# A change to a kernel

A Trainium2 kernel in raw Bass. Each change is traced through the code before it is run; then its result is given, and at the end why.

## The inputs

From the reference program:

~~~python
D_MODEL = 1024
BATCH = 1
SEQ = 512
DEPTH = 2
N_A_LAYERS = DEPTH // 2
N_B_LAYERS = DEPTH - N_A_LAYERS
FOX_HEADS = 16
FOX_HEAD_DIM = D_MODEL // FOX_HEADS
FOX_WIDTH = FOX_HEADS * FOX_HEAD_DIM
FOX_IN_COLS = 3 * FOX_WIDTH + FOX_HEADS
MLA_HEADS = 8
QK_NOPE_DIM = 128
QK_ROPE_DIM = 64
V_HEAD_DIM = 128
Q_LORA_RANK = 384
KV_LORA_RANK = 256
ROPE_BASE = 10000.0
D_FF = 4 * D_MODEL
Q_BLOCK = 128
EPS = 1e-6
DEPTH_2 = 1
N_BRANCH = 4
MIX = D_MODEL // 4
ML_HEADS = 4
ML_DH = MIX // ML_HEADS
ML_CHUNK = 64
GLA_HEADS = 4
GLA_DH = MIX // GLA_HEADS
GLA_RANK = 16
GLA_TAU = 16.0
GLA_CHUNK = 16
CONF_WIDTH = 31
SC_WIDTH = 3
FFN_WIDTH = 3
FFN_HIDDEN = ((8 * D_MODEL // 3 + 255) // 256) * 256
IN_WIDTH = sum(w for _, w in IN_SPLITS)
_drawn_inputs = setup_inputs
def setup_inputs(seed=0):
    out = dict(first_inputs(seed))
    for name, value in second_inputs(seed + 1).items():
        if name != "x":
            out[name + "_2"] = value
    return out
def setup_inputs(seed=0):
    import zlib
    import numpy as np
    out = dict(_drawn_inputs(seed))
    spreads = {}
    factors = {'norm_mix_g': 3.139,
     'kv_norm_g': 8.0,
     'mla_kv_a_norm_g': 7.94,
     'mla_q_a_norm_g': 8.0,
     'tm_post_g_2': 3.706,
     'cm_pre_g_2': 2.943,
     'cm_post_g_2': 4.022,
     'ml_i_bias_2': 64.0,
     'ml_f_bias_2': 51.592,
     'ml_norm_g_2': 8.0,
     'gla_a_bias_2': 6.506,
     'gla_norm_g_2': 8.0,
     'conf_dw_b_2': 8.0,
     'conf_ln_g_2': 8.0,
     'conf_ln_b_2': 44.5,
     'conf_out_b_2': 30.17,
     'merge_gate_b_2': 8.0}
    for name, (base, spread) in spreads.items():
        noise = np.random.default_rng([zlib.crc32(name.encode()), seed]).standard_normal(out[name].shape)
        drawn = base * np.exp(spread * noise) if base else spread * noise
        out[name] = __import__('jax').numpy.asarray(drawn.astype(out[name].dtype))
    for name, factor in factors.items():
        out[name] = (out[name] * factor).astype(out[name].dtype)
    return out
~~~

## The kernel

This version passes the check below. Parts that the changes do not touch are left out, as marked.

~~~python
from contextlib import ExitStack
import numpy as np
import concourse.bass as bass
from concourse import mybir
F32 = mybir.dt.float32
F32R = mybir.dt.float32r
BF16 = mybir.dt.bfloat16
I32 = mybir.dt.int32
ACT = mybir.ActivationFunctionType
ALU = mybir.AluOpType
AX_X = mybir.AxisListType.X
P = 128
T = 512
D = 1024
KT = D // P
PANEL = KT * P
# ... lines 17 to 47 left out
BRANCHES = 4
# ... lines 49 to 60 left out
PANEL0, at = {}, 0
for _name, _n in RUNS:
    PANEL0[_name] = at
    at += _n
N_PANELS = at
W_O_AT, EARLY_AT = (0, 1, 2, 3, 6, 7, 10, 11), (4, 5, 8, 9)
# ... lines 67 to 83 left out
N_VEC = at
# ... lines 85 to 96 left out
        for part in range(3):
# ... lines 98 to 131 left out
    for part in (conf, sc, ml, gla):
# ... lines 133 to 144 left out
    first = np.cumsum((0,) + FFN2_CHUNKS)
# ... lines 146 to 203 left out
class Steps:
    def __init__(self, sem):
        self.sem, self.count, self.moved = sem, 0, 0
    def mark(self, ins):
        ins.then_inc(self.sem, 1)
        self.count += 1
        return self.moved + self.count
# ... lines 211 to 217 left out
def program(nc, d, out, crow):
    with ExitStack() as ctx:
        def sb(name, shape, dt=F32):
            return ctx.enter_context(nc.sbuf_tensor(name, shape, dt))
        def sem(name):
            return ctx.enter_context(nc.semaphore(name))
        x = sb("x", [P, KT, T])
        b_hi = [sb(f"b_hi{i}", [P, KT, T], F32R) for i in range(3)]
        with nc.sbuf_tensor("early", [P, KT, T], F32) as early:
            pass
        b_lo = [sb(f"b_lo{i}", [P, KT, T], F32R) for i in (2, 0, 1)]
        b_lo = [b_lo[1], b_lo[2], b_lo[0]]
        w_raw = [sb(f"w_raw{i}", [P, PANEL]) for i in range(2)]
        w_hi = [sb(f"w_hi{i}", [P, PANEL], F32R) for i in range(2)]
        w_lo = [sb(f"w_lo{i}", [P, PANEL], F32R) for i in range(2)]
        vec = sb("vec", [P, N_VEC])
# ... lines 234 to 241 left out
        bank = [ctx.enter_context(nc.psum_tensor(f"bank{i}", [P, T], F32)) for i in range(8)]
        acc = bank[0:2]
# ... lines 244 to 316 left out
        merged = [ar(5), ar(6)]
# ... lines 318 to 327 left out
        def gate_at(j, m, b):
            return early_gate[BRANCHES * j + b] if isinstance(j, int) and j < 2 else gate[m][b]
# ... lines 330 to 335 left out
        early_hi, early_lo = ([b[1][:, 2 * p:2 * p + 2, :].rearrange("p a t -> p (a t)") for p in range(EARLY_W)]
                              for b in (b_hi, b_lo))
        narrow_hi, narrow_lo = ([e[1][:, h * PANEL // 2:(h + 1) * PANEL // 2] for h in range(2)] for e in (early_hi, early_lo))
        up_bank = acc + s_bank[0:2]
        hid_a, hid_v = ar(8), ar(9)
        ml_s_std = ar(31)
        rmin, rsum, rinv = small[:, 0:8], small[:, 8:16], small[:, 16:24]
        P_AT = [P * i * (i + 1) // 2 for i in range(QB)]
        FOX_PARTS = (((3, 0),), ((2, 0), (0, 3 * P)), ((1, 0),))
        TURNS = ((0,), (1, 3), (2,))
        T_AT = [0, P * QB, 2 * P * QB, P * (2 * QB - 1)]
        const_in, vec_in, rope_in = sem("const_in"), sem("vec_in"), sem("rope_in")
# ... lines 348 to 353 stand in the diff
        prep_hi, prep_lo = sem("prep_hi"), sem("prep_lo")
        norm_sum, norm_rstd, root_ln = sem("norm_sum"), sem("norm_rstd"), sem("root_ln")
        f_mm, f_abs, f_ln, f_cum = (sem(n) for n in ("f_mm", "f_abs", "f_ln", "f_cum"))
        crow_out, ones_set = sem("crow_out"), sem("ones_set")
        crow_in = [sem("crow_in0"), sem("crow_in1")]
# ... lines 359 to 366 left out
        dve_step = sem("dve_step")
# ... lines 368 to 391 left out
        gate_early, gate_done, branch_read, merge_out, merge_hi, merge_lo = (
            sem(n) for n in ("gate_early", "gate_done", "branch_read", "merge_out", "merge_hi", "merge_lo"))
# ... lines 394 to 398 left out
        TILE0, before = {}, 0
# ... lines 400 to 402 left out
        FREE0 = dict(TILE0, w_o=TILE0["mix_in"], ffn2=TILE0["mix_in"] + KT)
# ... lines 404 to 413 left out
        HID0 = {"ff_a": 0, "ff_b": FF_CHUNKS * KT, "ffn2": 2 * FF_CHUNKS * KT}
        HID_AT = [sum(FFN2_CHUNKS[:c]) for c in range(len(FFN2_CHUNKS))]
        FFN2_STEPS, first = [], 0
# ... lines 417 to 419 left out
        wflat = d["wstream"]
        block = ctx.enter_context(nc.Block())
        def load_x(eng, i):
            w = KT * T // X_PARTS
            eng.dma_start(x[:].rearrange("p k t -> p (k t)")[:, i * w:(i + 1) * w], d["xT"][:, i * w:(i + 1) * w])\
# ... lines 425 to 438 stand in the diff
            def load_run(first, n):
                assert first % 2 == 0 and n % 2 == 0
                with sp.Fori(first // 2, (first + n) // 2) as half:
                    for s in range(2):
                        load(s, 2 * half + s, (2 * half + s) * (P * PANEL), PANEL)
            n_ada, ada0 = 6 * KT, PANEL0["ff_a"] + KT
            load_run(2, ada0 - 2)
            sp.wait_ge(s_ready, 3 * FOX_HEADS)
            with sp.Fori(0, n_ada // 2) as half:
                for s in range(2):
                    load(s, 2 * half + (ada0 + s), (2 * half + (ada0 + s)) * (P * PANEL), PANEL)
                    sp.wait_ge(ada_done, 2 * half + s)
                    sp.dma_start(ada_w[s], d["ada"][bass.ds((2 * half + s) * P, P), :]).then_inc(ada_in[s], 16)
            load_run(ada0 + n_ada, PANEL0["mla"] - ada0 - n_ada)
            base = PANEL0["mla"] * P * PANEL
            with sp.Fori(0, MLA_HEADS) as h:
                load(0, 2 * h + PANEL0["mla"], h * (P * (Q_COLS + KV_COLS)) + base, Q_COLS)
                load(1, 2 * h + (PANEL0["mla"] + 1), h * (P * (Q_COLS + KV_COLS)) + (base + P * Q_COLS), KV_COLS)
            base += MLA_HEADS * P * (Q_COLS + KV_COLS)
            with sp.Fori(0, (PANEL0["mix_in"] - PANEL0["mla_out"]) // 2) as half:
                for s in range(2):
                    load(s, 2 * half + (PANEL0["mla_out"] + s), (2 * half + s) * (P * PANEL) + base, PANEL)
# ... lines 461 to 473 left out
            with sp.Fori(0, KT) as k:
                sp.wait_ge(x_done, k + (2 * KT + 1))
                sp.dma_start(out[:, bass.ds(k * T, T)], x[:, bass.ds(k, 1), :].rearrange("p a t -> p (a t)"))\
                  .then_inc(out_done, 16)
            sp.wait_ge(out_done, 16 * KT)
        @block.gpsimd
        def _(pool):
# ... lines 481 to 498 left out
            pool.dma_start(rope, d["rope"]).then_inc(rope_in, 16)
            pool.dma_start(fold_t[:, 0:P], d["fold"]).then_inc(rope_in, 16)
            pool.wait_ge(hid_lo, HID0["ffn2"])
# ... lines 502 to 515 left out
        def _(pe):
            def products(dst, slot, n, rhs_hi, rhs_lo, at, step, width=P, before_k=None):
                for k in range(n):
                    if before_k is not None:
                        before_k(k)
                    c = at + k * step
                    whi, wlo = w_hi[slot][:, c:c + width], w_lo[slot][:, c:c + width]
                    nc.tensor.matmul(dst, whi, rhs_hi(k), start=(k == 0), stop=False)
                    nc.tensor.matmul(dst, whi, rhs_lo(k), start=False, stop=False)
                    last = nc.tensor.matmul(dst, wlo, rhs_hi(k), start=False, stop=(k == n - 1))
                return last
            def panel_ready(g):
                pe.wait_ge(w_lo_done, g + 1)
# ... lines 529 to 531 left out
            def tile(g, t, slot, buf, n=KT, before_k=None, free=None):
                panel_ready(g)
                bank_free(t if free is None else free)
                products(acc[slot][:], slot, n, lambda k: b_hi[buf][:, k, :],
                         lambda k: b_lo[buf][:, k, :], 0, P, before_k=before_k).then_inc(mm_done, 1)
            def begin(run, s, buf, k0, k1):
# ... lines 538 to 547 left out
                if k1 == KT:
                    last.then_inc(mm_done, 1)
# ... lines 550 to 561 left out
            def ready_k(base):
                return lambda k: pe.wait_ge(prep_lo, base + k + 1)
            def sum_squares(norm, prepared, squares=ssum):
                pe.wait_ge(prep_lo, prepared)
# ... lines 566 to 618 left out
            def fox_tile(g, slot, before_k=None):
                tile(g, g, slot, 0, before_k=before_k)
            def forget_gates():
                pe.wait_ge(const_in, 16 * N_CONST)
# ... lines 623 to 630 left out
            def pair_logits(a, m, part):
                if not (isinstance(a, int) and a == 0 and part == 0):
                    pe.wait_ge(row_min, 6 * a + (2 * part - 1))
# ... lines 634 to 645 left out
            def pair_context(a, vm, c_end):
                pe.wait_ge(t_free, c_end)
                for kb in range(QB):
                    w = T - P * kb
                    for h in range(2):
                        rows = slice(FOX_DH * h, FOX_DH * (h + 1))
# ... lines 652 to 659 left out
                    pe.wait_ge(p_ready, 2 * a + (h + 1))
                    turn_free(c + i)
                    turn_unit(pair_probs[m][h], u, (bank + i) % 2).then_inc(t_ready, 1)
            def fox_step(pp, m, attend=True, late=True, start=False):
# ... lines 664 to 672 stand in the diff
                    turn_pair(p - 2, m, ((0, 2), (1, 0)), c, o)
                if attend:
                    pe.wait_ge(acc_free, 3 * p - 1)
                    pair_logits(p - 1, o, 0)
                    turn_values(3 * p - 1, c + 2 if late else 0, o if late else 0)
                fox_tile(3 * p + 1, o)
# ... lines 679 to 686 left out
                fox_tile(3 * p + 2, m)
# ... lines 688 to 715 left out
            def ffn(run, buf, hid, norm):
                for i, (what, c) in enumerate(FF_ORDER):
                    if what == "u":
                        segment(run, i * KT, KT, buf,
                                lead=(lambda: sum_squares(norm, PREP0[norm] + KT)) if i == 0 else None,
                                before_k=ready_k(PREP0[norm]) if i == 0 else None)
                    else:
                        first = HID0[run] + c * KT
                        segment(run, i * KT, KT, hid[c % 2],
                                before_k=lambda k, first=first: pe.wait_ge(hid_lo, first + k + 1))
# ... lines 726 to 732 left out
            def rope_keys():
                pe.wait_ge(acc_free, t0 + QKT + KVKT + 1)
                pe.wait_ge(rope_in, 32)
                nc.tensor.matmul(s_bank[0][:], fold_t[:, 0:P], kr_raw, start=True, stop=True).then_inc(kr_mm, 1)
            def mla_step(h, m, project=True, attend=True, late=True):
# ... lines 738 to 742 left out
                if project:
                    panel_ready(g)
                    for i, at in enumerate((0, NOPE)):
                        bank_free(t + i)
                        products(acc[i][:], 0, QKT, lambda k: b_hi[2][:, k, :], lambda k: b_lo[2][:, k, :],
                                 at, NOPE + 2 * ROPE).then_inc(mm_done, 1)
# ... lines 749 to 756 left out
                if project:
                    panel_ready(g + 1)
                    for i, at in enumerate((0, NOPE)):
                        bank_free(t + 2 + i)
                        products(acc[i][:], 1, KVKT, lambda k: b_hi[2][:, QKT + k, :],
                                 lambda k: b_lo[2][:, QKT + k, :], at, NOPE + VDIM).then_inc(mm_done, 1)
# ... lines 763 to 776 left out
            pe.wait_ge(acc_free, TILE0["mla_out"] - 1)
# ... lines 778 to 792 left out
            for f in range(KT):
# ... lines 794 to 802 left out
                if f % (KT // 2) == KT // 2 - 1:
                    last.then_inc(mm_done, 1)
                last = nc.tensor.matmul(acc[0][:], early_hi[0][:, w], b_lo[0][:, f, :], start=False, stop=(f == KT - 1),
                                        skip_group_check=True)
            last.then_inc(mm_done, 1)
            pe.wait_ge(x_sum, KT + 2)
            sum_squares("final", PREP0["final"] + KT)
            def mix_tile(i, slot):
# ... lines 811 to 813 left out
                products(acc[slot][:], slot, KT, lambda k: b_hi[0][:, k, :], lambda k: b_lo[0][:, k, :], 0, P)\
                    .then_inc(mm_done, 1)
# ... lines 816 to 832 left out
            def feature_sum(src, ready, count, done):
                pe.wait_ge(ready, count)
# ... lines 835 to 1007 left out
            def branch_tiles(j, m):
                panel_ready(5 * j + (g0 + (BRANCHES if isinstance(j, int) and j == KT - 1 else 2 * BRANCHES)))
                for b in range(BRANCHES):
# ... lines 1011 to 1013 left out
                    else:
                        pe.wait_ge(branch_read, 4 * j + (b - 3))
                    products(branch_bank[b][:], m, 2, lambda k: b_hi[1][:, 2 * b + k, :], lambda k: b_lo[1][:, 2 * b + k, :],
                             2 * b * P, P).then_inc(mm_done, 1)
# ... lines 1018 to 1028 left out
            pe.wait_ge(branch_read, BRANCHES * (KT - 1) + 1)
            for j in range(KT):
                tile(PANEL0["w_o"] + W_O_AT[j], TILE0["w_o"] + j, j % 2, 2,
                     before_k=(lambda k: pe.wait_ge(merge_lo, k + 1)) if j == 0 else None, free=FREE0["w_o"] + j)
# ... lines 1033 to 1036 left out
            def first_hidden():
# ... lines 1038 to 1046 left out
                def third(p, f):
                    ins = nc.tensor.matmul(up_bank[p][:], early_hi[p][:, f * P:(f + 1) * P], b_lo[0][:, f, :], start=False,
                                           stop=(f == KT - 1), skip_group_check=True)
                    if f == KT - 1:
                        ins.then_inc(mm_done, 1)
# ... lines 1052 to 1063 left out
                for s in range(2):
                    panel_ready(g0 + EARLY_W + s)
                    pe.wait_ge(acc_free, f0 + s + 1)
                    products(acc[s][:], s, KT, lambda k: b_hi[0][:, k, :], lambda k: b_lo[0][:, k, :], 0, P).then_inc(mm_done, 1)
                with pe.Fori(EARLY_W // 2 + 1, FFN2_CHUNKS[0]) as half:
                    for s in range(2):
                        tile(2 * half + (g0 + s), 2 * half + (TILE0["ffn2"] + s), s, 0, free=2 * half + (f0 + s))
            for what, c, first in FFN2_STEPS:
# ... lines 1072 to 1076 left out
                else:
                    segment("ffn2", first, KT, 1 + c % 2, depth=n,
                            before_k=lambda k, at=at: pe.wait_ge(hid_lo, at + k + 1))
            sum_squares("ffn_y", PREP0["ffn_y"] + KT)
        @block.scalar
        def _(act):
            def split(half, slot, width, used, to=None):
                act.wait_ge(w_in[slot], 16 * half + 16)
                if used is not None:
                    act.wait_ge(mm_done, used)
                to = w_hi[slot][:, 0:width] if to is None else to
                nc.scalar.activation(to, w_raw[slot][:, 0:width], ACT.Copy).then_inc(w_hi_done, 1)
# ... lines 1089 to 1114 left out
            def prepare(np, src, tile_free, k, s, gain, dst, width=D):
                if tile_free is not None:
                    act.wait_ge(acc_free, tile_free)
                if not (isinstance(np, int) and np < 2):
                    act.wait_ge(prep_lo, np - 1)
                for buf, at, g in zip(dst[0], dst[1], gain):
                    g_col = vec[:, bass.ds(k + VEC[g], 1)]
                    act.activation(b_hi[buf][:, bass.ds(k + at, 1), :].rearrange("p a t -> p (a t)"), src, ACT.Copy,
# ... lines 1123 to 1129 left out
            def inverse_root(dst, mean, bias, done):
                act.wait_ge(root_ln, roots.mark(act.activation(dst, mean, ACT.Ln, bias=bias)))
                act.activation(dst, dst, ACT.Exp, scale=-0.5).then_inc(done, 1)
            def root(norm, dst=rstd, bias=eps):
                act.wait_ge(norm_sum, NORM[norm] + 1)
                inverse_root(dst, c_bank[:], bias, norm_rstd)
            def ready_root():
                act.preload_act_table_set("natural_log_exp_and_others")
            for i in range(X_PARTS):
                load_x(act, i)
            ready_root()
            act.wait_ge(vec_in, 16)
            for k in range(KT):
# ... lines 1143 to 1150 stand in the diff
                if k >= 2:
                    act.wait_ge(start_sum, k - 1)
                act.activation(sq[k % 2], x[:, k, :], ACT.Square).then_inc(start_sq, 1)
                if k == 3:
                    split(0, 1, PANEL, None)
# ... lines 1156 to 1167 left out
            def read_probs(n, m, c, par):
                if not (isinstance(n, int) and n < 2):
                    act.wait_ge(pv_done, n - 1)
                for u, (at, w) in enumerate(((0, T), (T, T), (2 * T, T // 2))):
                    act.wait_ge(t_ready, c + (u + 1))
                    act.activation(probs_t[m][:, at:at + w], t_bank[(par + u) % 2][:, 0:w], ACT.Copy).then_inc(t_free, 1)
            def read_values(m, c, par):
                act.wait_ge(t_ready, c + 1)
                act.activation(v_tok[m], t_bank[par][:], ACT.Copy).then_inc(t_free, 1)
# ... lines 1177 to 1180 left out
            def pair_exponentials(a, m, part):
                for h in range(2):
                    act.wait_ge(row_min, 6 * a + (2 * part + h + 1))
# ... lines 1184 to 1188 left out
            def read_pair(a, units, c, bank):
                for i, (h, u) in enumerate(units):
# ... lines 1191 to 1194 left out
                    act.activation(probs_t[h][:, at:at + w], t_bank[(bank + i) % 2][:, 0:w], ACT.Copy).then_inc(t_free, 1)
# ... lines 1196 to 1245 left out
            def ffn(run, hid, before, norm, last_mid):
                for i, (what, c) in enumerate(FF_ORDER):
                    t0 = TILE0[run] + i * KT
                    def square(j, s, t0=t0, c=c):
# ... lines 1250 to 1255 left out
                        act.activation(b_hi[hid[c % 2]][:, bass.ds(j, 1), :].rearrange("p a t -> p (a t)"), ff_s[s],
                                       ACT.Copy).then_inc(sq_hi, 1)
# ... lines 1258 to 1330 left out
            def squares_of(norm, src, ready, count):
                def mid(j, s):
                    act.wait_ge(prep_lo, j + (PREP0[norm] - 1))
# ... lines 1334 to 1389 left out
            def conf_high():
# ... lines 1391 to 1394 left out
                for i in range(2):
                    act.wait_ge(ln_act, i + 1)
                    act.activation(b_hi[1][:, 4 + i, :], conf_u[i], ACT.Copy).then_inc(ln_hi, 1)
            def short_high():
                for j in range(2):
                    act.wait_ge(sc_out, j + 1)
                    act.activation(b_hi[1][:, 6 + j, :], sc_u[j], ACT.Copy).then_inc(sc_hi, 1)
            def values_read(first, dst, src):
                for i in range(2):
                    act.wait_ge(v_turned, first + i + 1)
                    act.activation(dst[i], src[i][:], ACT.Copy).then_inc(v_read, 1)
# ... lines 1406 to 1442 left out
            def high(i, src):
                act.wait_ge(head_out, i + 1)
                act.activation(b_hi[1][:, i, :], src, ACT.Copy).then_inc(head_hi, 1)
# ... lines 1446 to 1490 left out
            def keys_read(c):
                act.wait_ge(kd_turned, c + 1)
                act.activation(gla_b[c], s_bank[2][:], ACT.Copy).then_inc(kd_read, 1)
# ... lines 1494 to 1505 left out
            def gate_kept(n):
                act.wait_ge(mm_done, t0 + n + 1)
# ... lines 1508 to 1544 left out
            def gate_of(j, m, b):
                early = isinstance(j, int) and j < 2
                bank = s_bank[(BRANCHES * j + b) % 2] if early else gate_bank[b]
                act.wait_ge(mm_done, 8 * j + (t0 + b - 3))
                if not early:
                    act.wait_ge(branch_read, 4 * j + (b - 7))
                act.activation(gate_at(j, m, b), bank[:], ACT.Sigmoid,
                               bias=vec[:, bass.ds(j + (VEC["gate_b"] + b * KT), 1)]).then_inc(gate_done, 1)
            def merged_high(j, m):
# ... lines 1554 to 1559 stand in the diff
                act.wait_ge(x_done, KT)
                act.activation(sq_x[m], x_tile(k), ACT.Square).then_inc(res_sq, 1)
            def merge_tile(j, jj, m):
                for p, used in enumerate((-8, -4, -3, -2, -1)):
                    i = 5 * m + p - 1
                    split(5 * jj + (half0 + i // 2), i % 2, PANEL, 8 * j + (t0 + used))
# ... lines 1566 to 1569 left out
                    if p == 2:
                        x_squares(j - 2, m)
            gate_of(1, 1, 2)
            gate_of(1, 1, 3)
            merge_tile(2, 1, 0)
            merge_tile(3, 1, 1)
            with act.Fori(2, KT // 2) as jj:
# ... lines 1577 to 1585 stand in the diff
                act.wait_ge(prep_lo, j + (PREP0["mix_y"] - 1))
                act.wait_ge(mm_done, j + (TILE0["w_o"] + 1))
                act.activation(sq[s], acc[s][:], ACT.Square).then_inc(prep_hi, 1)
                act.activation(ar(y_at + j), acc[s][:], ACT.Copy, scale=gain).then_inc(u_out, 1)
# ... lines 1590 to 1605 stand in the diff
            early_split(0)
            mixed(1)
            early_split(1)
            w_o_split(4, t0 + 3)
            mixed(2)
            w_o_split(5, t0 + 4)
# ... lines 1612 to 1614 left out
            w_o_split(6, t0 + 5)
            mixed(4)
            w_o_split(7, t0 + 6)
            mixed(5)
            mixed(6)
            split(up0 + 2, 0, PANEL, t0 + 7)
            mixed(7)
            root("mix_y")
            split(up0 + 2, 1, PANEL, t0 + 8)
# ... lines 1624 to 1630 left out
            for what, c, first in FFN2_STEPS:
# ... lines 1632 to 1634 left out
                if what == "u":
                    def tap(j, is_v, t0=t0, hid_j=hid0 - HID0["ffn2"], last=2 * HID_T, bank=acc):
                        act.wait_ge(mm_done, 2 * j + (t0 + is_v + 1))
                        w_at = VEC["ffn_w"] + 2 * last + is_v * HID_T + hid_j
                        if not (isinstance(j, int) and j == 0 and hid_j == 0):
                            act.wait_ge(hid_lo if is_v else hid_out, j + (hid_j + (HID0["ffn2"] if is_v else 0)))
                        act.activation(hid_v if is_v else hid_a, bank[is_v][:], ACT.Copy,
                                       scale=vec[:, bass.ds(j + w_at, 1)]).then_inc(tap_last, 1)
# ... lines 1643 to 1690 left out
        def _(dve):
            steps = Steps(dve_step)
            def own(ins):
                dve.wait_ge(dve_step, steps.mark(ins))
            def split(half, slot, width=PANEL, early=None):
                dve.wait_ge(w_hi_done, 2 * half + (slot + 1))
                lo, hi = (w_lo[slot][:, 0:width], w_hi[slot][:, 0:width]) if early is None else early
                dve.tensor_tensor(lo, w_raw[slot][:, 0:width], hi.bitcast(F32), ALU.subtract).then_inc(w_lo_done, 1)
# ... lines 1699 to 1735 left out
            def clear(squares=ssum):
                own(dve.memset(squares, 0.0))
            def prepare(np, src, k, s, gain, dst, squares=ssum):
                dve.wait_ge(prep_hi, np + 1)
                for buf, at, g in zip(dst[0], dst[1], gain):
                    g_col = vec[:, bass.ds(k + VEC[g], 1)]
                    dve.scalar_tensor_tensor(b_tile(b_lo[buf], k + at), src, g_col,
                                             b_tile(b_hi[buf], k + at).bitcast(F32), ALU.mult, ALU.subtract)
                if not (isinstance(np, int) and np == 0):
                    dve.wait_ge(prep_lo, np)
                dve.tensor_tensor(squares, squares, sq[s], ALU.add).then_inc(prep_lo, 1)
            def prepare_x(norm, gain, dst):
                return lambda j, s: prepare(j + PREP0[norm], x_tile(j), j, s, gain, dst)
            def root_set(norm):
                dve.wait_ge(norm_rstd, NORM[norm] + 1)
            def add_to_x(t0):
                def evac(j, s):
                    dve.wait_ge(mm_done, j + (t0 + 1))
                    dve.tensor_tensor(x_tile(j), acc[s][:], x_tile(j), ALU.add).then_inc(acc_free, 1)
                return evac
            dve.wait_ge(vec_in, 16)
            clear()
            for k in range(KT):
                if k % (KT // X_PARTS) == 0:
                    dve.wait_ge(x_in[k // (KT // X_PARTS)], 16)
# ... lines 1761 to 1768 stand in the diff
            dve.wait_ge(ws_hi_done, 1)
            dve.tensor_tensor(ws_lo, ws_raw, ws_hi.bitcast(F32), ALU.subtract).then_inc(ws_lo_done, 1)
            for k in range(KT):
                dve.wait_ge(start_sq, k + 1)
                if k:
                    dve.wait_ge(start_sum, k)
                dve.tensor_tensor(ssum, ssum, sq[k % 2], ALU.add).then_inc(start_sum, 1)
# ... lines 1776 to 1787 left out
            def normalise(n, m):
                dve.wait_ge(p_exp, 3 * n + 3)
                own(dve.reciprocal(rinv[:, 4 * m:4 * m + 4], rsum[:, 4 * m:4 * m + 4]))
                for qb in range(QB):
                    part = probs[m][:, P_AT[qb]:P_AT[qb] + P * (qb + 1)]
# ... lines 1793 to 1804 left out
            def sum_forget_gates():
# ... lines 1806 to 1809 left out
                dve.tensor_tensor_scan(z, fz[1], a, 0.0, ALU.mult, ALU.add).then_inc(f_cum, 1)
            def pair_rows(dst, t, slot, scale):
                dve.wait_ge(mm_done, t + 1)
                dve.scalar_tensor_tensor(dst, acc[slot][:], scale, rstd, ALU.mult, ALU.mult).then_inc(acc_free, 1)
            def pair_minima(a, m, part):
                for h in range(2):
                    dve.wait_ge(s_ready, 6 * a + (2 * part + h + 1))
# ... lines 1817 to 1824 left out
            def pair_normalise(a, m, h):
                dve.wait_ge(p_exp, 6 * a + (h + 5))
                own(dve.reciprocal(rinv[:, 4 * h:4 * h + 4], rsum[:, 4 * h:4 * h + 4]))
                for qb in range(QB):
                    part = pair_probs[m][h][:, P_AT[qb]:P_AT[qb] + P * (qb + 1)]
                    last = dve.tensor_scalar(part, part, rinv[:, 4 * h + qb:4 * h + qb + 1], None, ALU.mult)
                last.then_inc(p_ready, 1)
            def fox_step(pp, m, attend=True, late=True):
# ... lines 1833 to 1858 left out
                dve.wait_ge(mm_done, 3 * p + 3)
                if attend:
                    dve.wait_ge(t_ready, 7 * p - 8 if late else 1)
                dve.tensor_tensor(v_t, acc[m][:], rstd, ALU.mult).then_inc(acc_free, 1)
# ... lines 1863 to 1883 left out
            def conditions():
                dve.wait_ge(ada_done, 6 * KT)
                own(dve.tensor_tensor(mod[:], mod[:], vec[:, VEC["ada_b"]:VEC["ada_b"] + 6 * KT], ALU.add))
                for i, gain, plus in ((1, "tm_pre_g", 1.0), (2, "tm_post_g", 0.0), (4, "cm_pre_g", 1.0), (5, "cm_post_g", 0.0)):
                    part = mod[:, i * KT:(i + 1) * KT]
                    last = dve.scalar_tensor_tensor(part, part, plus, vec[:, VEC[gain]:VEC[gain] + KT], ALU.add, ALU.mult)
                own(last)
                part = mod[:, KT:2 * KT]
                dve.tensor_tensor(part, part, vec[:, VEC["final_g"]:VEC["final_g"] + KT], ALU.mult).then_inc(mod_ready, 1)
            def ffn(run, hid, evac, post, norm, last_post, beside):
                for i, (what, c) in enumerate(FF_ORDER):
                    t0 = TILE0[run] + i * KT
                    def relu(j, s, t0=t0, c=c):
                        n = j + (HID0[run] + c * KT)
                        dve.wait_ge(mm_done, j + (t0 + 1))
                        if not (isinstance(n, int) and n < 2):
                            dve.wait_ge(ff_sq, n - 1)
                        dve.scalar_tensor_tensor(ff_t[s], acc[s][:], 0.0, rstd, ALU.max, ALU.mult).then_inc(acc_free, 1)
                    def low(j, s, c=c):
                        n = j + (HID0[run] + c * KT)
                        dve.wait_ge(sq_hi, n + 1)
                        dve.tensor_tensor(b_tile(b_lo[hid[c % 2]], j), ff_s[s],
                                          b_tile(b_hi[hid[c % 2]], j).bitcast(F32), ALU.subtract).then_inc(hid_lo, 1)
# ... lines 1907 to 1948 left out
            def low_tile(i):
                dve.wait_ge(mm_done, t0 + i + 1)
                dve.tensor_tensor(low[i], acc[i % 2][:], rstd, ALU.mult).then_inc(acc_free, 1)
# ... lines 1952 to 2087 left out
            def short(i):
# ... lines 2089 to 2093 left out
                for tap in range(1, SC_W):
                    ins = dve.scalar_tensor_tensor(sc_u[i], sc_pad[:, at + tap:at + tap + T], col("sc_w", 2 * tap + i),
# ... lines 2096 to 2110 left out
            def long_taps(first, turns, tap0):
                with dve.Fori(0, turns) as half:
                    steps.enter(half, 4 * TAPS)
                    for s in range(2):
                        split(half + (half0 + first // 2), s)
                        for t in range(TAPS):
                            for i in range(2):
                                dve.wait_ge(dve_step, steps.moved + steps.count - 1)
# ... lines 2119 to 2172 left out
            def head_low(i, src):
                dve.wait_ge(head_hi, i + 1)
                dve.tensor_tensor(b_lo[1][:, i, :], src, b_hi[1][:, i, :].bitcast(F32), ALU.subtract).then_inc(head_lo, 1)
# ... lines 2176 to 2195 left out
            dve.wait_ge(dve_step, steps.count)
# ... lines 2197 to 2260 left out
            half0, t0 = PANEL0["merge"] // 2, TILE0["merge"]
            def branches(j, m):
                for b in range(BRANCHES):
                    g = gate_at(j, m, b)
                    ahead = BRANCHES * (1 if isinstance(j, int) and j == KT - 1 else 2)
                    dve.wait_ge(mm_done, 8 * j + (t0 + ahead + b + 1))
                    dve.wait_ge(gate_done, 4 * j + (b + 1))
                    if b == 2:
                        bias = vec[:, bass.ds(j + VEC["conf_out_b"], 1)]
                        ins = dve.scalar_tensor_tensor(g, branch_bank[b][:], bias, g, ALU.add, ALU.mult)
# ... lines 2271 to 2281 stand in the diff
                dve.tensor_tensor(b_tile(b_lo[2], j), merged[m], b_tile(b_hi[2], j).bitcast(F32), ALU.subtract)\
                   .then_inc(merge_lo, 1)
            def x_sums(k, m):
                dve.wait_ge(res_sq, k + 1)
                if isinstance(k, int) and k == 0:
                    dve.tensor_copy(ssum_x, sq_x[m]).then_inc(res_sum, 1)
                else:
                    dve.wait_ge(res_sum, k)
                    dve.tensor_tensor(ssum_x, ssum_x, sq_x[m], ALU.add).then_inc(res_sum, 1)
            def merge_tile(j, jj, m):
                for p in range(5):
# ... lines 2293 to 2298 left out
                    if p == 3:
                        x_sums(j - 2, m)
            merge_tile(2, 1, 0)
            merge_tile(3, 1, 1)
            with dve.Fori(2, KT // 2) as jj:
                steps.enter(jj - 2, 4)
                merge_tile(2 * jj, jj, 0)
# ... lines 2306 to 2315 stand in the diff
                    dve.tensor_copy(y_tile(j), acc[s][:]).then_inc(acc_free, 1)
                return evac
            def mixed_sums(j):
                s = j % 2
                def into(sums, src):
                    return dve.tensor_tensor(sums, sums, src, ALU.add) if j else dve.tensor_copy(sums, src)
                dve.wait_ge(prep_hi, j + (PREP0["mix_y"] + 1))
                dve.wait_ge(prep_lo, j + PREP0["mix_y"])
                into(ssum, sq[s]).then_inc(prep_lo, 1)
                dve.wait_ge(u_out, j + 1)
                if j:
                    dve.wait_ge(xu_sum, j)
                product = steps.mark(dve.tensor_tensor(x_u, x[:, j, :], ar(y_at + j), ALU.mult))
                dve.wait_ge(acc_free, j + (FREE0["w_o"] + 1))
# ... lines 2330 to 2344 stand in the diff
            early_split(0)
            mixed_sums(1)
            early_split(1)
            w_o_split(4)
            mixed_sums(2)
            w_o_split(5)
# ... lines 2351 to 2353 left out
            w_o_split(6)
            mixed_sums(4)
            w_o_split(7)
            mixed_sums(5)
            mixed_sums(6)
            split(up0 + 2, 0)
# ... lines 2360 to 2362 left out
            own(dve.tensor_tensor(cm_mean, mean_bank[0][:], rstd, ALU.mult))
            dve.wait_ge(mix_mean, 2)
            own(dve.scalar_tensor_tensor(cm_mean, mean_bank[1][:], 2.0, cm_mean, ALU.mult, ALU.add))
# ... lines 2366 to 2371 left out
            def x_new(k):
                dve.wait_ge(dve_step, to_add[k])
                dve.tensor_tensor(x[:, k, :], x[:, k, :], ar(y_at + k), ALU.add).then_inc(x_done, 1)
# ... lines 2375 to 2388 left out
            def add_normed(scale):
# ... lines 2390 to 2393 left out
                for k in range(KT):
                    now, v = v, scaled(k + 1) if k + 1 < KT else None
                    dve.wait_ge(dve_step, now)
                    dve.scalar_tensor_tensor(x[:, k, :], y[k], mod[:, scale * KT + k:scale * KT + k + 1], x[:, k, :],
                                             ALU.mult, ALU.add).then_inc(x_done, 1)
            lead0 = lead1 = nothing
            for what, c, first in FFN2_STEPS:
                n, f0 = FFN2_CHUNKS[c], FREE0["ffn2"] + first
                half0, t0 = (PANEL0["ffn2"] + first) // 2, TILE0["ffn2"] + first
                if what == "u":
                    def taps(j, is_v, f0=f0, hid_j=HID_AT[c], bank=acc):
                        dst = hid_v if is_v else hid_a
                        dve.wait_ge(tap_last, 2 * j + (2 * hid_j + is_v + 1))
                        for tap in (1, 0):
                            back = FFN_W - 1 - tap
                            w = vec[:, bass.ds(j + (VEC["ffn_w"] + tap * 2 * HID_T + is_v * HID_T + hid_j), 1)]
                            ins = dve.scalar_tensor_tensor(dst[:, back:T], bank[is_v][:, 0:T - back], w, dst[:, back:T],
# ... lines 2411 to 2454 left out
                else:
                    def add_to_y(j, s, t0=t0):
                        dve.wait_ge(mm_done, j + (t0 + 1))
                        dve.tensor_tensor(y_tile(j), acc[s][:], y_tile(j), ALU.add).then_inc(acc_free, 1)
# ... lines 2459 to 2488 left out
~~~

## The check

Each version is built for the chip and then run in the instruction-level simulator with its race detector on. The run must end, and the outputs must be finite and agree with the reference within bounds. A version can fail by a data race, a semaphore race, a deadlock, NaN or inf, wrong values, a read of memory that it has not written, or a refusal by the build. The simulator fills memory that was never written with NaN and refuses most reads of bytes that still belong to an earlier tile. The race detector takes semaphore waits and drains, with what follows from them, as order. Queue order serves between TensorE's matmuls and transposes, except in the row-tile case below; on another engine it does not order a compute instruction's write after an earlier compute instruction's read, whatever the distance. It also counts as data races, when nothing orders them, two engines on one PSUM bank and 32-partition quadrant, reads included; two matmuls from different row tiles of one tiling mode into one bank and quadrant; and two Pool instructions in which different Q7 cores both read or both write the same 16 partitions, the cores being counted from each operand's start partition. A wait on an engine's compute instruction covers its earlier compute instructions. Most reads of SBUF or PSUM bytes last written under another tensor's name are refused, padding included.

## Change 1, to the kernel above

~~~diff
--- before.py
+++ after.py
@@ -348,6 +348,7 @@
         X_PARTS = 4
         x_in = [sem(f"x_in{i}") for i in range(X_PARTS)]
         w_in = [sem("w_in0"), sem("w_in1")]
+        w_first, first_hi, first_lo = sem("w_first"), sem("first_hi"), sem("first_lo")
         w_hi_done, w_lo_done = sem("w_hi_done"), sem("w_lo_done")
         ws_hi_done, ws_lo_done = sem("ws_hi_done"), sem("ws_lo_done")
         mm_done, acc_free = sem("mm_done"), sem("acc_free")
@@ -425,14 +426,17 @@
                .then_inc(x_in[i], 16)
         @block.sync
         def _(sp):
-            sp.dma_start(vec[:], d["vecs"]).then_inc(vec_in, 16)
+            sp.dma_start(vec[:, 0:KT], d["vecs"][:, 0:KT]).then_inc(vec_in, 16)
             def load(slot, g, at, width):
                 if not (isinstance(g, int) and g < 2):
                     sp.wait_ge(w_lo_done, g - 1)
                 src = wflat[bass.ds(at, P * width)].rearrange("(p c) -> p c", p=P)
                 sp.dma_start(w_raw[slot][:, 0:width], src).then_inc(w_in[slot], 16)
-            load(0, 0, 0, PANEL)
+            first = wflat[0:P * PANEL].rearrange("(p c) -> p c", p=P)
+            sp.dma_start(w_raw[0][:, 0:PANEL // 2], first[:, 0:PANEL // 2]).then_inc(w_first, 16)
+            sp.dma_start(w_raw[0][:, PANEL // 2:PANEL], first[:, PANEL // 2:PANEL]).then_inc(w_in[0], 16)
             sp.dma_start(ws_raw, d["wsmall"]).then_inc(const_in, 16)
+            sp.dma_start(vec[:, KT:N_VEC], d["vecs"][:, KT:N_VEC]).then_inc(vec_in, 16)
             load(1, 1, P * PANEL, PANEL)
             sp.dma_start(ident[:], d["ident"]).then_inc(const_in, 16)
             sp.dma_start(mask_q[:], d["mask_q"]).then_inc(const_in, 16)
@@ -664,9 +668,19 @@
                 p = 2 * pp + m
                 c = 7 * p - 11
                 o = 1 - m
-                fox_tile(3 * p, m, ready_k(0) if start else None)
                 if start:
+                    def ready(k):
+                        if k == 0:
+                            pe.wait_ge(first_lo, 1)
+                        if k == KT // 2:
+                            panel_ready(0)
+                        pe.wait_ge(prep_lo, k + 1)
+                    products(acc[0][:], 0, KT, lambda k: b_hi[0][:, k, :], lambda k: b_lo[0][:, k, :], 0, P, before_k=ready)\
+                        .then_inc(mm_done, 1)
                     forget_gates()
+                else:
+                    fox_tile(3 * p, m)
+                if start:
                     pe.wait_ge(start_sum, KT)
                     sum_squares("fox", KT)
                 if late:
@@ -1143,8 +1157,13 @@
                 if k % (KT // X_PARTS) == 0:
                     act.wait_ge(x_in[k // (KT // X_PARTS)], 16)
                 act.activation(b_hi[0][:, k, :], x[:, k, :], ACT.Copy, scale=col("mix_g0", k)).then_inc(prep_hi, 1)
+                if k == 0:
+                    act.wait_ge(w_first, 16)
+                    act.activation(w_hi[0][:, 0:PANEL // 2], w_raw[0][:, 0:PANEL // 2], ACT.Copy).then_inc(first_hi, 1)
                 if k == 1:
-                    split(0, 0, PANEL, None)
+                    act.wait_ge(w_in[0], 16)
+                    act.activation(w_hi[0][:, PANEL // 2:PANEL], w_raw[0][:, PANEL // 2:PANEL], ACT.Copy).then_inc(w_hi_done, 1)
+            act.wait_ge(vec_in, 32)
             act.wait_ge(const_in, 16 * N_CONST)
             act.activation(ws_hi, ws_raw, ACT.Copy).then_inc(ws_hi_done, 1)
             for k in range(KT):
@@ -1554,6 +1573,8 @@
                 act.wait_ge(merge_out, j + 1)
                 act.activation(b_hi[2][:, bass.ds(j, 1), :].rearrange("p a t -> p (a t)"), merged[m], ACT.Copy)\
                    .then_inc(merge_hi, 1)
+            def w_o_split(j, used):
+                split((PANEL0["w_o"] + W_O_AT[j]) // 2, j % 2, PANEL, used)
             def x_squares(k, m):
                 if not (isinstance(k, int) and k < 2):
                     act.wait_ge(res_sum, k - 1)
@@ -1577,9 +1598,8 @@
                 merge_tile(2 * jj, jj, 0)
                 merge_tile(2 * jj + 1, jj, 1)
             split(half0 + (5 * KT - 1) // 2, 1, PANEL, t0 + 8 * KT - 8)
+            w_o_split(0, TILE0["w_o"] - BRANCHES)
             merged_high(KT - 2, 0)
-            for k in range(KT - 2, KT):
-                x_squares(k, k % 2)
             ready_root()
             def mixed(j):
                 s, gain = j % 2, mod[:, 2 * KT + j:2 * KT + j + 1]
@@ -1590,16 +1610,15 @@
                 if j >= 2:
                     act.wait_ge(u_sum, j - 1)
                 act.activation(sq_u[s], acc[s][:], ACT.Square, scale=gain).then_inc(acc_free, 1)
-            def w_o_split(j, used):
-                split((PANEL0["w_o"] + W_O_AT[j]) // 2, j % 2, PANEL, used)
             def early_split(p):
                 split((PANEL0["w_o"] + EARLY_AT[p]) // 2, p % 2, PANEL, None, early_hi[p])
             t0 = TILE0["w_o"]
             up0 = PANEL0["ffn2"] // 2
             up0 = PANEL0["ffn2"] // 2
-            w_o_split(0, t0 - BRANCHES)
             w_o_split(1, t0)
             merged_high(KT - 1, 1)
+            for k in range(KT - 2, KT):
+                x_squares(k, k % 2)
             w_o_split(2, t0 + 1)
             mixed(0)
             w_o_split(3, t0 + 2)
@@ -1761,8 +1780,12 @@
                 dve.wait_ge(prep_hi, k + 1)
                 dve.scalar_tensor_tensor(b_lo[0][:, k, :], x[:, k, :], col("mix_g0", k), b_hi[0][:, k, :].bitcast(F32),
                                          ALU.mult, ALU.subtract).then_inc(prep_lo, 1)
-                if k == 1:
-                    split(0, 0)
+                if k < 2:
+                    part = slice(k * PANEL // 2, (k + 1) * PANEL // 2)
+                    dve.wait_ge((first_hi, w_hi_done)[k], 1)
+                    dve.tensor_tensor(w_lo[0][:, part], w_raw[0][:, part], w_hi[0][:, part].bitcast(F32), ALU.subtract)\
+                       .then_inc((first_lo, w_lo_done)[k], 1)
+            dve.wait_ge(vec_in, 32)
             dve.wait_ge(const_in, 16 * N_CONST)
             dve.tensor_copy(ident_b[:], ident[:])
             dve.tensor_copy(mask_b[:], mask_q[:])
@@ -2271,11 +2294,15 @@
                     else:
                         ins = dve.tensor_tensor(g, branch_bank[b][:], g, ALU.mult)
                     ins.then_inc(branch_read, 1)
-                if not (isinstance(j, int) and j < 2):
-                    dve.wait_ge(merge_hi, j - 1)
+                    if b == 2:
+                        if not (isinstance(j, int) and j < 2):
+                            dve.wait_ge(merge_hi, j - 1)
+                        dve.wait_ge(branch_read, 4 * j + 2)
+                        both = steps.mark(dve.tensor_tensor(merged[m], gate_at(j, m, 0), gate_at(j, m, 1), ALU.add))
+                dve.wait_ge(branch_read, 4 * j + 3)
+                dve.wait_ge(dve_step, both)
+                own(dve.tensor_tensor(merged[m], merged[m], gate_at(j, m, 2), ALU.add))
                 dve.wait_ge(branch_read, 4 * j + BRANCHES)
-                own(dve.tensor_tensor(merged[m], gate_at(j, m, 0), gate_at(j, m, 1), ALU.add))
-                own(dve.tensor_tensor(merged[m], merged[m], gate_at(j, m, 2), ALU.add))
                 dve.tensor_tensor(merged[m], merged[m], gate_at(j, m, 3), ALU.add).then_inc(merge_out, 1)
             def merged_low(j, m):
                 dve.wait_ge(merge_hi, j + 1)
@@ -2306,10 +2333,11 @@
                 merge_tile(2 * jj + 1, jj, 1)
             steps.leave(KT // 2 - 2)
             split(half0 + (5 * KT - 1) // 2, 1)
+            def w_o_split(j):
+                split((PANEL0["w_o"] + W_O_AT[j]) // 2, j % 2)
             branches(KT - 2, 0)
+            w_o_split(0)
             merged_low(KT - 2, 0)
-            for k in range(KT - 2, KT):
-                x_sums(k, k % 2)
             def keep(t0):
                 def evac(j, s):
                     dve.wait_ge(mm_done, j + (t0 + 1))
@@ -2330,15 +2358,14 @@
                 into(ssum_u, sq_u[s]).then_inc(u_sum, 1)
                 dve.wait_ge(dve_step, product)
                 into(ssum_xu, x_u).then_inc(xu_sum, 1)
-            def w_o_split(j):
-                split((PANEL0["w_o"] + W_O_AT[j]) // 2, j % 2)
             def early_split(p):
                 split((PANEL0["w_o"] + EARLY_AT[p]) // 2, p % 2, early=(early_lo[p], early_hi[p]))
             up0 = PANEL0["ffn2"] // 2
-            w_o_split(0)
             branches(KT - 1, 1)
             w_o_split(1)
             merged_low(KT - 1, 1)
+            for k in range(KT - 2, KT):
+                x_sums(k, k % 2)
             w_o_split(2)
             mixed_sums(0)
             w_o_split(3)
~~~

### Trace

1. Hunks in order.
   - `w_first`, `first_hi`, `first_lo`: three new semaphores.
   - Sync queue: the `vec` load becomes two DMAs, columns 0:KT and KT:N_VEC, both on `vec_in`. Panel 0 becomes two half loads, on `w_first` and `w_in[0]`.
   - Tensor `fox_step`: the start tile waits on the halves, and is written out with `products` into `acc[0]`.
   - Scalar start: panel 0 is split in halves, and a wait `vec_in` 32 is added.
   - Scalar merge end: `w_o_split` is defined earlier, `w_o_split(0)` goes ahead of `merged_high(KT - 2, 0)`, and the last two `x_squares` go later.
   - Vector start: half splits and a wait `vec_in` 32.
   - Vector `branches`: the first merge add goes ahead of branch 3.
   - Vector merge end: `w_o_split(0)` and `x_sums` are reordered like the scalar side.

2. Panel 0, sizes. PANEL is 8 * 128 = 1024, so each half is 512 columns. The first DMA writes `w_raw[0][:, 0:512]`, the second 512:1024, from the same flat view with the same rows. The scalar engine at k = 0 waits `w_first` 16 and casts the low half; at k = 1 it waits `w_in[0]` 16 and casts the high half, incrementing `w_hi_done` to 1. Each semaphore has one DMA behind its first 16, so neither wait is ambiguous. At k = 3 `split(0, 1, ...)` makes `w_hi_done` 2, as before.

3. The vector engine at k = 0 waits `first_hi` 1, at k = 1 `w_hi_done` 1, with slices 0:512 and 512:1024. It increments `first_lo` and then `w_lo_done`. Could the panel 2 load overwrite `w_raw[0]` while the low half is still read? That load waits `w_lo_done` 1, set by the later vector instruction, and a wait on an engine's compute instruction covers its earlier compute ones. The slot reuse is ordered, and `w_in[0]` next reaches 32 only after that.

4. Tensor start tile: k = 0 waits `first_lo` 1 and `prep_lo` 1; k = 3 reads columns 384:512, still in the low half; k = 4 calls `panel_ready(0)`, which waits `w_lo_done` 1, and reads from 512; k = 7 ends at 1024. The `first_lo` increment follows the wait on `first_hi`, so `w_hi` is covered too. `mm_done` goes up once, as in `tile`. `acc[0]` is at its first tile, so dropping `bank_free` removes no earlier reader that the printed lines show. Could the start cycle? Scalar k = 0 needs only DMAs, vector k = 0 needs scalar k = 0, and k = 1 follows alike; no cycle.

5. The `vec` load. The sync queue issues `sp.dma_start(vec[:, 0:KT], ...).then_inc(vec_in, 16)`, the two half panels, `ws_raw`, and `sp.dma_start(vec[:, KT:N_VEC], ...).then_inc(vec_in, 16)`. No `wait_ge` stands between the first and the last of these. Scalar and vector engines both begin with `wait_ge(vec_in, 16)` and then read `col("mix_g0", k)`. Does 16 mean that the first DMA has landed?

6. The Trainium skill's DMA page says that a DMA's completion count is up to 16 separate increments from engines that finish independently, that completion is not FIFO per issuing engine, and that two DMAs in flight on one semaphore can let a wait pass on a mixture of their increments. Here `vec_in` can reach 16 from, for example, 12 increments of the first DMA and 4 of the second, while four engines' share of columns 0:KT is still missing. Issue order on the sync queue does not remove this. The later `wait_ge(vec_in, 32)` is safe, since it needs every increment, but it comes after the k loop that uses the gains.

7. Could something hold the second `vec` DMA until both waits at 16 have passed? Only a wait on the sync engine before its issue would do it, and the block's first wait is inside `load` for g of 2 or more, in `load_run(2, ada0 - 2)`, after that DMA. `load(1, 1, ...)` has g = 1 and skips its wait. By contrast `const_in` is waited at its total `16 * N_CONST`, `rope_in` at its total of 32, and `x_in` has one semaphore per part. So the wait at 16 on `vec_in` is one that different increments can meet.

8. `branches`: branch 3's product is issued, with the add of gates 0 and 1 before it, at b = 2. The add waits `branch_read` 4j + 2, that is branches 0 and 1; for j = 2 that is 10. `merged[m]` was last read by the scalar cast of j - 2, covered by `merge_hi` j - 1, and by `merged_low` on the vector engine, an earlier instruction covered by the `branch_read` wait. The second add waits 4j + 3 and `both`; `own` then waits for itself; the third waits 4j + 4. Steps per tile remain two (`steps.mark`, `own`), so two tiles keep the 4 in `steps.enter(jj - 2, 4)`. No stale read shows.

9. Merge end. Scalar `w_o_split(0)` waits `mm_done` TILE0["w_o"] - 4, meaning all but the four branch tiles of j = 7, whose panel is in slot 1; slot 0 is free. The vector counterpart comes after `branches(KT - 2, 0)`, so `branch_read` is 28 before it waits for the cast, and the tensor engine can go on. `merged_high(6)` needs `merge_out` 7, already supplied. Split order agrees on both engines.

10. `x_squares(6)` and (7) wait `res_sum` 5 and 6; the vector sums run after `merged_low(7)`, which needs only `merge_hi` 8, issued by the scalar engine before the squares. No cycle results. Readers of `ssum_x` are in omitted lines.

11. Ranking. The merge reorder and the half panels close on printed waits. The two `vec` DMAs share `vec_in` with a wait at the midpoint and nothing ordering them, on every schedule; a data race on columns 0:KT is the consequence of that same fault. The forecast is a semaphore race on `vec_in`, met at the start of the kernel.

Verdict before the run: it fails with a semaphore race (chance of passing: 9 in 100).

### Result

The version failed with a semaphore race.

~~~text
SemaphoreRace: SP (I-56) increments semaphore 101:vec_in from 16 to 32 and is not ordered after DVE (I-9158)'s wait for it >= 16, which can be met by SP (I-52) (incremented it to 16) and also by this update: on hardware the wait may pass after either.
~~~

## Trying a fix

Step 5 of the trace found this fault. SP (I-52) and SP (I-56) are the `vec` loads of columns 0:KT and KT:N_VEC; DVE (I-9158) waits at 16. The message names only DVE, but ACT's wait has the same slip. The first load needs its own semaphore.

~~~diff
--- before.py
+++ after.py
@@ -350,4 +350,5 @@
         w_in = [sem("w_in0"), sem("w_in1")]
         w_first, first_hi, first_lo = sem("w_first"), sem("first_hi"), sem("first_lo")
+        vec_first = sem("vec_first")
         w_hi_done, w_lo_done = sem("w_hi_done"), sem("w_lo_done")
         ws_hi_done, ws_lo_done = sem("ws_hi_done"), sem("ws_lo_done")
@@ -427,5 +428,5 @@
         @block.sync
         def _(sp):
-            sp.dma_start(vec[:, 0:KT], d["vecs"][:, 0:KT]).then_inc(vec_in, 16)
+            sp.dma_start(vec[:, 0:KT], d["vecs"][:, 0:KT]).then_inc(vec_first, 16)
             def load(slot, g, at, width):
                 if not (isinstance(g, int) and g < 2):
@@ -1153,5 +1154,5 @@
                 load_x(act, i)
             ready_root()
-            act.wait_ge(vec_in, 16)
+            act.wait_ge(vec_first, 16)
             for k in range(KT):
                 if k % (KT // X_PARTS) == 0:
@@ -1164,5 +1165,5 @@
                     act.wait_ge(w_in[0], 16)
                     act.activation(w_hi[0][:, PANEL // 2:PANEL], w_raw[0][:, PANEL // 2:PANEL], ACT.Copy).then_inc(w_hi_done, 1)
-            act.wait_ge(vec_in, 32)
+            act.wait_ge(vec_in, 16)
             act.wait_ge(const_in, 16 * N_CONST)
             act.activation(ws_hi, ws_raw, ACT.Copy).then_inc(ws_hi_done, 1)
@@ -1773,5 +1774,5 @@
                     dve.tensor_tensor(x_tile(j), acc[s][:], x_tile(j), ALU.add).then_inc(acc_free, 1)
                 return evac
-            dve.wait_ge(vec_in, 16)
+            dve.wait_ge(vec_first, 16)
             clear()
             for k in range(KT):
@@ -1786,5 +1787,5 @@
                     dve.tensor_tensor(w_lo[0][:, part], w_raw[0][:, part], w_hi[0][:, part].bitcast(F32), ALU.subtract)\
                        .then_inc((first_lo, w_lo_done)[k], 1)
-            dve.wait_ge(vec_in, 32)
+            dve.wait_ge(vec_in, 16)
             dve.wait_ge(const_in, 16 * N_CONST)
             dve.tensor_copy(ident_b[:], ident[:])
~~~

Each `vec` load now has a semaphore of its own and each wait names that load's full 16, so no other increment can meet it. Scalar and vector engines wait on both before later columns are used. The patch adds one semaphore. Any left-out wait at 16 on `vec_in` would now mean the second load only, which is likely harmless. A second fault in the merge reorder, hidden by this early stop, is the larger risk. Chance of passing: 82 in 100.

The patched version passed the check.

The run confirms that separate semaphores cure the fault under the checker; the patched version was not run on a chip. No order beyond the change's intent is added, and the early gain load, the half panels and the moved merge work all stay. The remark before this run on left-out waits on `vec_in` was a guess about lines not printed, and the pass gives no sign of harm there. That `mix_g0` lies in columns 0:KT is set in left-out lines; the pass bears it out, since the loop reads it with only the first load awaited.

## Why change 1 failed

By the checker's rule, when several DMAs increment one semaphore, an increment that a wait did not count is safe only when ordered after the wait or after the increments counted. The Trainium skill's DMA page gives the ground: engines finish independently. Before the change, one DMA filled `vec`, so its total was awaited. A run on the chip could give wrong values (not tried): the gains `mix_g0` could be read before they have all landed.

The trace in hindsight. The forecast was right, and steps 5 to 7 decided it; all three hold. The recounts agree: `branch_read` 10 at j = 2 and 28 after `branches(KT - 2, 0)`, two steps per tile, and `res_sum` 5 and 6. Step 4 on `bank_free`, step 9 on the last `mm_done` counts and step 10 on `ssum_x` lean on left-out lines. The patched version leaves the half panels, the earlier merge add and the moved `w_o_split(0)` as they are, so its pass clears those doubts under the checker, though no run tested any of these hunks alone. The race on columns 0:KT in step 11 has the same cause, and is gone with it.

To carry over. When several DMAs increment one semaphore, as after a load is split, check each wait at less than their total: every increment that it does not count must be ordered after the wait or after the increments that it counts.
